# A change to a kernel

A Trainium2 kernel in Tile for eight cores. Each change is traced through the code before it is run; then its result is given, and at the end why.

## The inputs

From the reference program:

~~~python
D_MODEL = 1024
BATCH = 1
SEQ = 256
DEPTH = 2
N_MEM = 256
BLOCK_Q = 128
EPS = 1e-6
ROPE_THETA = 10000.0
DA_HEADS = 4
DA_DIM = 64
DA_QK = DA_HEADS * 2 * DA_DIM
DA_V = DA_HEADS * 2 * DA_DIM
SB_HEADS = 4
SB_DIM = 128
SB_W = SB_HEADS * SB_DIM
GD_HEADS = 4
GD_DIM = 128
GD_W = GD_HEADS * GD_DIM
GD_CONV = 4
GD_CHUNK = 64
N_BRANCH = 3
IN_SPLITS = (DA_QK, DA_QK, DA_V, SB_W, SB_W, SB_W, GD_W, GD_W, GD_W, GD_W, GD_HEADS, GD_HEADS, N_BRANCH * D_MODEL)
D_IN = 2 * DA_QK + DA_V + 3 * SB_W + 4 * GD_W + 2 * GD_HEADS + N_BRANCH * D_MODEL
X_HEADS = 4
X_DIM = 128
X_W = X_HEADS * X_DIM
D_FF_DENSE = 2816
N_EXPERTS = 8
TOP_K = 2
D_FF_EXPERT = 3584
N_DENSE_LAYERS = (DEPTH + 1) // 2
N_MOE_LAYERS = DEPTH // 2
kernel_name = 'hybrid_diff_stickbreak_deltanet_moe'
~~~

The reference program's inputs, by name, type and shape, before any split over the cores:

~~~text
x: bfloat16 [1, 256, 1024]
mem: bfloat16 [1, 256, 1024]
norm_mix: bfloat16 [2, 1024]
w_in: bfloat16 [2, 1024, 8200]
gd_conv: bfloat16 [2, 4, 1536]
lam_q1: bfloat16 [2, 64]
lam_k1: bfloat16 [2, 64]
lam_q2: bfloat16 [2, 64]
lam_k2: bfloat16 [2, 64]
da_subln: bfloat16 [2, 128]
gd_a_log: bfloat16 [2, 4]
gd_dt_bias: bfloat16 [2, 4]
gd_norm: bfloat16 [2, 128]
w_br_a: bfloat16 [2, 512, 1024]
w_br_b: bfloat16 [2, 512, 1024]
w_br_c: bfloat16 [2, 512, 1024]
w_out: bfloat16 [2, 1024, 1024]
norm_x: bfloat16 [2, 1024]
norm_mem: bfloat16 [2, 1024]
w_q_x: bfloat16 [2, 1024, 512]
w_kv_x: bfloat16 [2, 1024, 1024]
w_o_x: bfloat16 [2, 512, 1024]
norm_ffn: bfloat16 [2, 1024]
w_gate_dense: bfloat16 [1, 1024, 2816]
w_up_dense: bfloat16 [1, 1024, 2816]
w_down_dense: bfloat16 [1, 2816, 1024]
w_router: bfloat16 [1, 1024, 8]
w_gate_exp: bfloat16 [1, 8, 1024, 3584]
w_up_exp: bfloat16 [1, 8, 1024, 3584]
w_down_exp: bfloat16 [1, 8, 3584, 1024]
norm_final: bfloat16 [1024]
~~~

## The kernel

This version passes the check below. Parts that the changes do not touch are left out, as marked.

~~~python
import math
import numpy as np
import ml_dtypes
import concourse.bass as bass
import concourse.tile as tile
from concourse import mybir
BF = mybir.dt.bfloat16
F16 = mybir.dt.float16
F32 = mybir.dt.float32
I32 = mybir.dt.int32
A = mybir.AluOpType
AF = mybir.ActivationFunctionType
AX = mybir.AxisListType
ALL = ("core_a", "core_b", "hbm")
GRP = [list(range(8))]
EPS = 1e-6
NEG = -1.0e30
RS128 = 128.0 ** -0.5
def input_shard_spec():
    return {
        "w_br_a": (None, None, ALL),
        "w_br_b": (None, None, ALL),
# ... lines 23 to 36 left out
def _tables():
# ... lines 38 to 46 left out
        same = (i[:, None] // (2 * s)) == (i[None, :] // (2 * s))
# ... lines 48 to 63 left out
    C = np.zeros((128, 256), np.float32)
    S = np.zeros((128, 256), np.float32)
    for p in range(128):
        C[p] = c[:, p % 32]
# ... lines 68 to 70 left out
    t["iota"] = np.tile(np.arange(256, dtype=np.float32)[None], (128, 1))
    t["eye8"] = np.eye(8, dtype=np.float32)
    return t
def kernel(tc, ins, outs):
# ... lines 75 to 82 left out
    def table(name, dt):
        key = (name, dt)
        if key not in tb:
            arr = tabs[name]
            if dt == BF:
                arr = arr.astype(ml_dtypes.bfloat16)
            elif dt == F16:
                arr = arr.astype(np.float16)
            tb[key] = nc.inline_tensor(np.ascontiguousarray(arr), name=f"tab_{name}_{dt.name if hasattr(dt, 'name') else dt}".replace(".", "_"))
        return tb[key]
    from contextlib import ExitStack
    es = ExitStack()
    with es:
        reg = es.enter_context(tc.sbuf_pool(name="reg", bufs=1))
        pp = es.enter_context(tc.psum_pool(name="ps", bufs=4))
        flip = [0]
        def PS(shape, dt=F32, tag=None):
            if tag is None:
                flip[0] ^= 1
                tag = "go"[flip[0]]
            return pp.tile(shape, dt, tag="ps" + tag, name="ps" + tag)
        def PG(shape, dt=F32):
            return PS(shape, dt, "g")
        def PO(shape, dt=F32):
            return PS(shape, dt, "o")
        KB = 1024
        SLOT = 24 * KB
        BYTES = {BF: 2, F16: 2, F32: 4, I32: 4}
        def R(shape, dt, name, off):
            return reg.tile(shape, dt, name=name, offset=off)
        class Area:
            def __init__(self, base, limit):
                self.base, self.cur, self.limit, self.memo = base, base, limit, {}
            def __call__(self, shape, dt, name, tag=None):
                tag = tag or name
# ... lines 118 to 120 left out
                n = (n + 31) // 32 * 32
                if tag not in self.memo:
                    self.memo[tag] = (self.cur, n)
                    self.cur += n
                    assert self.cur <= self.limit, (name, self.cur, self.limit)
                off, size = self.memo[tag]
                assert n <= size, (name, n, size)
                return R(shape, dt, name, off)
        LOW = 7 * SLOT
        TOP = LOW + 39 * KB + 768
        CT = Area(LOW, LOW + 11 * KB)
        MA = Area(LOW + 11 * KB, TOP)
        MIX = Area(5 * SLOT, 7 * SLOT)
        FFA = Area(5 * SLOT, 7 * SLOT)
        agC = MA([128, 8, 296], BF, "agC0", "agC")
        MB = Area(LOW + 11 * KB + 4736, TOP)
        AG = {"agA", "agB", "agC", "agD"}
        class _W:
            cur = MIX
        area = _W()
        def W(shape, dt, name, tag=None):
            if tag in AG and area.cur is not MB or tag == "agC":
                return MA(shape, dt, name, tag)
            return area.cur(shape, dt, name, tag)
        mm = nc.tensor.matmul
        act = nc.scalar.activation
        V = nc.vector
        G = nc.gpsimd
        nc.scalar.preload_act_table_set("natural_log_exp_and_others")
        def after(ins, prev):
            tc.add_manual_dep(ins.ins, prev.ins.name, mybir.DependencyInfo(mybir.DependencyClass.Sync, mybir.DependencyReason.DATA), reason="pace")
        pace = []
        def bulk(out, in_, depth=3):
            d = nc.sync.dma_start(out=out, in_=in_)
            if len(pace) >= depth:
                after(d, pace[-depth])
            pace.append(d)
# ... lines 158 to 160 left out
        U = CT([128, 128], F32, "U")
        lneg = MA([128, 128], F32, "lneg")
        lvl = MA([128, 7, 128], F16, "lvl")
        msb = MA([128, 2, 128], BF, "msb")
        mda = MA([128, 256], BF, "mda")
        rope = MA([128, 512], F32, "rope")
        iota = CT([128, 256], F32, "iota")
        onesb = CT([128, 128], BF, "onesb")
        onesf = CT([128, 256], F32, "onesf")
        onehot = CT([128, 8], F32, "onehot")
        epsc = CT([128, 1], F32, "epsc")
        onec = CT([128, 1], F32, "onec")
        cb = MA([128, 4, 128], BF, "cb")
        rows = R([8, 128], BF, "rows", 4 * SLOT + 12 * KB + 0)
        rowb = R([25, 128], BF, "rowb", 4 * SLOT + 12 * KB + 256)
        rowc = R([24, 128], BF, "rowc", 4 * SLOT + 12 * KB + 512)
        gt = CT([128, 33], F32, "gt")
        gtc = CT([128, 24], F32, "gtc")
        lamv = MIX([128, 4, 2, 64], BF, "lamv")
        lamp = MIX([128, 2, 2, 64], F32, "lamp")
        lams = MIX([128, 2, 2], F32, "lams")
        neglam = MA([128, 2], F32, "neglam")
        subg = MA([128, 2], F32, "subg")
        alog = MA([128, 2, 2], BF, "alog")
        nexpA = MA([128, 2], F32, "nexpA")
        sgn = MA([128, 2, 2], F32, "sgn")
        dtv = MA([128, 2, 2, 2], F32, "dtv")
        gfin = CT([128, 1024], BF, "gfin")
        wr = CT([128, 8], BF, "wr")
        wrf = CT([128, 8], F32, "wrf")
        diag = MA([128, 12, 128], F16, "diag")
        xin = R([128, 2, 1024], BF, "xin", 3 * SLOT)
        memin = R([128, 2, 1024], BF, "memin", 3 * SLOT + 4 * KB)
        memg = [R([128, 8, 256], F16, "memg%d" % l, 3 * SLOT + 8 * KB + l * 4 * KB) for l in range(2)]
        xg0 = R([128, 8, 256], F16, "xg0", 3 * SLOT + 16 * KB)
        xown = R([128, 2, 128], BF, "xown", 3 * SLOT + 20 * KB)
        S = nc.sync
        S.dma_start(out=rows[0:8, :], in_=ins["norm_mix"][0].rearrange("(a p) -> a p", p=128))
        for b in range(2):
            S.dma_start(out=xin[:, b, :], in_=ins["x"][0, b * 128:(b + 1) * 128, :])
        S.dma_start(out=cb[:], in_=table("cb", BF)[:, :].rearrange("p (a q) -> p a q", a=4))
        for s3 in (1, 0, 2):
            S.dma_start(out=rowc[s3 * 4:s3 * 4 + 4, :], in_=ins["gd_conv"][0, :, bass.ds(s3 * 512 + g * 128, 128)])
        for l in range(2):
            G.dma_start(out=alog[:, 0, l:l + 1], in_=ins["gd_a_log"][l:l + 1, bass.ds(g, 1)].to_broadcast([128, 1]))
            G.dma_start(out=alog[:, 1, l:l + 1], in_=ins["gd_dt_bias"][l:l + 1, bass.ds(g, 1)].to_broadcast([128, 1]))
        G.dma_start(out=rowb[0:16, :], in_=ins["norm_mem"][:, :].rearrange("l (a p) -> (l a) p", p=128))
        G.dma_start(out=rowb[16:18, :], in_=ins["da_subln"][:, :])
        G.dma_start(out=rowb[18:20, :], in_=ins["gd_norm"][:, :])
        G.dma_start(out=rowb[20:21, :], in_=ins["norm_mix"][1:2, bass.ds(pid * 128, 128)])
        G.dma_start(out=rowb[21:23, :], in_=ins["norm_x"][:, :])
        G.dma_start(out=rowb[23:25, :], in_=ins["norm_ffn"][:, :])
        V.tensor_copy(identb[:], cb[:, 0, :])
# ... lines 214 to 220 left out
        def load_layer_win(l, base):
            d = {}
            DM = (lambda out, in_: bulk(out, in_, 2)) if l else (lambda out, in_: nc.sync.dma_start(out=out, in_=in_))
            wgd = R([128, 4, 8, 128], BF, f"wgd{l}", base)
            wab = R([128, 8, 8], BF, f"wab{l}", base + 8 * KB)
            wv = R([128, 8, 2, 128], BF, f"wv{l}", base + 8 * KB + 128)
            wsb = R([128, 2, 8, 128], BF, f"wsb{l}", base + 12 * KB + 128)
            wda = R([128, 2, 8, 128], BF, f"wda{l}", base + 16 * KB + 128)
            wga = R([128, 3, 8, 128], BF, f"wga{l}", base + 20 * KB + 128)
            wdsw = R([128, 2, 8, 128], BF, f"wdsw{l}", base + 26 * KB + 128)
            def ld(dst, off):
                DM(out=dst, in_=win[l, :, bass.ds(off, 128)].rearrange("(k p) n -> p k n", p=128))
            for i, o in enumerate((3584, 3072)):
                ld(wgd[:, i], o + g * 128)
            if l == 0:
                nc.sync.dma_start(out=lvl[:], in_=table("lvl", F16)[:, :, :])
            DM(out=wab[:], in_=win[l, :, 5120:5128].rearrange("(k p) n -> p k n", p=128))
            ld(wgd[:, 2], 4096 + g * 128)
            ld(wsb[:, 0], 1536 + g * 128)
            ld(wsb[:, 1], 2048 + g * 128)
            if l == 0:
                nc.sync.dma_start(out=msb[:], in_=table("msb", BF)[hs, :].rearrange("p (b q) -> p b q", b=2))
            ld(wv[:, :, 0, :], 2560 + g * 128)
            ld(wv[:, :, 1, :], 1024 + g * 128)
            if l == 0:
                nc.sync.dma_start(out=rope[:], in_=table("rope", F32)[:, :])
                nc.sync.dma_start(out=mda[:], in_=table("mda", BF)[hs, :])
                for i, nme in enumerate(("lam_q1", "lam_k1", "lam_q2", "lam_k2")):
                    nc.sync.dma_start(out=lamv[:, i], in_=ins[nme][:, :].rearrange("l d -> (l d)").unsqueeze(0).to_broadcast([128, 128]).rearrange("p (l d) -> p l d", l=2))
            ld(wda[:, 0], 0 + g * 128)
            ld(wda[:, 1], 512 + g * 128)
            ld(wgd[:, 3], 4608 + g * 128)
            d.update(wgd=wgd, wab=wab, wv=wv, wsb=wsb, wda=wda, wga=wga, wdsw=wdsw, ldg=lambda: [ld(wga[:, i], 5128 + i * 1024 + pid * 128) for i in range(3)])
            return d
        def load_layer_small(l, base):
            d = {}
            DM = (lambda out, in_: bulk(out, in_, 2)) if l else (lambda out, in_: nc.sync.dma_start(out=out, in_=in_))
            wbr = R([128, 3, 4, 128], BF, f"wbr{l}", base)
            wo = R([128, 8, 128], BF, f"wo{l}", base + 3 * KB)
            wq = R([128, 8, 128], BF, f"wq{l}", base + 5 * KB)
            wox = R([128, 4, 128], BF, f"wox{l}", base + 7 * KB)
            for i, nme in enumerate(("w_br_a", "w_br_b", "w_br_c")):
                DM(out=wbr[:, i], in_=ins[nme][l].rearrange("(k p) n -> p k n", p=128))
            DM(out=wo[:], in_=ins["w_out"][l].rearrange("(k p) n -> p k n", p=128))
            DM(out=wq[:], in_=ins["w_q_x"][l].rearrange("(k p) n -> p k n", p=128))
            DM(out=wox[:], in_=ins["w_o_x"][l].rearrange("(k p) n -> p k n", p=128))
            d.update(wbr=wbr, wo=wo, wq=wq, wox=wox)
            return d
        def load_wkv(l):
            wkv = R([128, 2, 8, 128], BF, f"wkv{l}", 4 * SLOT + 4 * KB + l * 4 * KB)
            for i in range(2):
                nc.sync.dma_start(out=wkv[:, i], in_=ins["w_kv_x"][l, :, bass.ds(i * 512 + g * 128, 128)].rearrange("(k p) n -> p k n", p=128))
            return wkv
        lw[0] = load_layer_win(0, 0)
        V.memset(onesb[:], 1.0)
# ... lines 276 to 281 left out
        lw[0]["ldg"]()
        lw[0].update(load_layer_small(0, 32 * KB))
        S.dma_start(out=xown[:], in_=ins["x"][0, :, bass.ds(pid * 128, 128)].rearrange("(b p) d -> p b d", p=128))
        nc.sync.dma_start(out=memin[:], in_=ins["mem"][0].rearrange("(b p) d -> p b d", p=128))
        wkvs = [load_wkv(0), load_wkv(1)]
        FC = [(0, 128), (128, 128), (256, 96)]
        wfg = R([128, 8, 352], BF, "wfg", 2 * SLOT)
        wfu = R([128, 8, 352], BF, "wfu", 2 * SLOT + 5632)
        wfd = R([128, 3, 1024], BF, "wfd", 2 * SLOT + 11264)
        nc.sync.dma_start(out=wfg[:], in_=ins["w_gate_dense"][0].rearrange("(k p) n -> p k n", p=128))
        nc.sync.dma_start(out=wfu[:], in_=ins["w_up_dense"][0].rearrange("(k p) n -> p k n", p=128))
        for i, (o, n) in enumerate(FC):
            nc.sync.dma_start(out=wfd[0:n, i, :], in_=ins["w_down_dense"][0, o:o + n, :])
        S.dma_start(out=onehot[:], in_=table("eye8", F32)[bass.ds(pid, 1), :].to_broadcast([128, 8]))
        S.dma_start(out=iota[:], in_=table("iota", F32)[:, :])
        S.dma_start(out=gfin[:], in_=ins["norm_final"][:].unsqueeze(0).to_broadcast([128, 1024]))
        S.dma_start(out=wr[:], in_=ins["w_router"][0])
        for l in (1,):
            for s3 in range(3):
                S.dma_start(out=rowc[l * 12 + s3 * 4:l * 12 + s3 * 4 + 4, :], in_=ins["gd_conv"][l, :, bass.ds(s3 * 512 + g * 128, 128)])
        def moe_load(i):
            sl = [4, 3, 2, 0, 1, 5, 6][i]
            a = R([128, 8, 512], BF, f"mg{i}", sl * SLOT)
            b = R([128, 8, 512], BF, f"mu{i}", sl * SLOT + 8 * KB)
            c = R([128, 4, 1024], BF, f"md{i}", sl * SLOT + 16 * KB)
            for q in range(4):
                bulk(a[:, q * 2:q * 2 + 2], ins["w_gate_exp"][0, 0, q * 256:(q + 1) * 256, i * 512:(i + 1) * 512].rearrange("(k p) n -> p k n", p=128))
            for q in range(4):
                bulk(b[:, q * 2:q * 2 + 2], ins["w_up_exp"][0, 0, q * 256:(q + 1) * 256, i * 512:(i + 1) * 512].rearrange("(k p) n -> p k n", p=128))
            for q in range(4):
                bulk(c[:, q], ins["w_down_exp"][0, 0, i * 512 + q * 128:i * 512 + (q + 1) * 128, :])
            mg_.append(a), mu_.append(b), md_.append(c)
        mg_, mu_, md_ = [], [], []
        psg = PG([128, 8], BF)
        nc.tensor.transpose(psg[:], rows[:], identb[0:8, 0:8])
        V.tensor_copy(gt[:, 0:8], psg[:])
        def gains_conv(l):
            ps = PO([128, 24], BF)
            if l == 0:
                nc.tensor.transpose(ps[:, 0:12], rowc[0:12, :], identb[0:12, 0:12])
            else:
                nc.tensor.transpose(ps[:, 0:24], rowc[0:24, :], identb[0:24, 0:24])
            V.tensor_copy(gtc[:, l * 12:l * 12 + 12], ps[:, l * 12:l * 12 + 12])
        def gains_b():
            ps = PO([128, 25], BF)
            nc.tensor.transpose(ps[:], rowb[:], identb[0:25, 0:25])
            V.tensor_copy(gt[:, 8:33], ps[:])
        def gcol(i):
            return gt[:, i:i + 1]
        def rsqrt_act(dst, src, scale):
            act(dst, src, AF.Ln, bias=epsc[:], scale=scale)
            act(dst, dst, AF.Exp, scale=-0.5)
        def sigmoid_act(dst, yc, n=128):
            act(dst, yc, AF.Exp, scale=-1.0)
            act(dst, dst, AF.Ln, bias=onec[0:n])
            act(dst, dst, AF.Exp, scale=-1.0)
        def bcast_rstd(rtok, dst):
            ps = PS([128, 2, 128])
            for b in range(2):
                dg = W([128, 128], F32, "dg", "dg%d" % b)
                V.tensor_scalar(dg[:], identf[:], rtok[:, b:b + 1], None, op0=A.mult)
                mm(ps[:, b, :], onesf[:, 0:128], dg[:], start=True, stop=True)
            V.tensor_copy(dst[:], ps[:].rearrange("p b q -> p (b q)"))
        cnt = [0]
        def exchange(dst, src, pat, kind):
            with tc.collective(replica_groups=GRP, shared_outs=[dst], sems=1) as cc:
                (rs,) = cc.sems
                inc = cc.remote_dma_broadcast_einops(dst, src, remote_sem=rs, **{kind: pat})
                cc.wait_inc(rs, inc, acquire=[dst])
        def dt_prep():
            act(nexpA[:], alog[:, 0, :], AF.Exp)
            V.tensor_scalar(nexpA[:], nexpA[:], -1.0, None, op0=A.mult)
            for l in range(2):
                V.tensor_copy(dtv[:, l, :, 0], alog[:, 1, l:l + 1].to_broadcast([128, 2]))
        def lam_prep():
            G.tensor_tensor(lamp[:], lamv[:, 0:4:2].rearrange("p a l d -> p l a d"), lamv[:, 1:4:2].rearrange("p a l d -> p l a d"), op=A.mult)
            V.tensor_reduce(lams[:], lamp[:], axis=AX.X, op=A.add)
            act(lams[:], lams[:], AF.Exp)
            V.tensor_tensor(neglam[:], lams[:, :, 1], lams[:, :, 0], op=A.subtract)
            LI = [0.8 - 0.6 * math.exp(-0.3 * l) for l in range(2)]
            for l in range(2):
                V.tensor_scalar(neglam[:, l:l + 1], neglam[:, l:l + 1], -LI[l], None, op0=A.add)
                V.tensor_scalar(subg[:, l:l + 1], gcol(24 + l), 1.0 - LI[l], None, op0=A.mult)
        mssq = W([128, 2], F32, "mssq")
        mjunk = R([128, 1024], BF, "mjunk", 4 * SLOT)
        mrt = MA([128, 2], F32, "mrt")
        mrb = W([128, 256], F32, "mrb")
        kT = MA([128, 2, 256], F16, "kT")
        vM = MA([128, 2, 2, 128], F16, "vM")
        def mem_prep():
            for b in range(2):
                act(mjunk[:], memin[:, b, :], AF.Square, accum_out=mssq[:, b:b + 1])
            rsqrt_act(mrt[:], mssq[:], 1.0 / 1024)
            bcast_rstd(mrt, mrb)
            for k in range(8):
                ps = PO([128, 2, 128], BF)
                for b in range(2):
                    nc.tensor.transpose(ps[:, b, :], memin[:, b, k * 128:(k + 1) * 128], identb[:])
                V.tensor_scalar(memg[0][:, k, :], ps[:].rearrange("p b q -> p (b q)"), gcol(8 + k), None, op0=A.mult)
                act(memg[1][:, k, :], ps[:].rearrange("p b q -> p (b q)"), AF.Copy, scale=gcol(16 + k))
        def mem_kv(l):
            w = wkvs[l]
            ps = PS([128, 256])
            for k in range(8):
                mm(ps[:], w[:, 0, k, :], memg[l][:, k, :], start=(k == 0), stop=(k == 7))
            V.tensor_tensor(kT[:, l, :], ps[:], mrb[:], op=A.mult)
            for b in range(2):
                ps = PS([128, 128])
                for k in range(8):
                    mm(ps[:], memg[l][:, k, b * 128:(b + 1) * 128], w[:, 1, k, :], start=(k == 0), stop=(k == 7))
                act(vM[:, l, b, :], ps[:], AF.Copy, scale=mrt[:, b:b + 1])
# ... lines 393 to 395 left out
        xssq = W([128, 2], F32, "xssq")
        xjunk = R([128, 1024], BF, "xjunk", 4 * SLOT + 2 * KB)
        for b in range(2):
            act(xjunk[:], xin[:, b, :], AF.Square, accum_out=xssq[:, b:b + 1])
        for k in range(8):
            ps = PS([128, 2, 128], BF)
            for b in range(2):
                nc.tensor.transpose(ps[:, b, :], xin[:, b, k * 128:(k + 1) * 128], identb[:])
            if k in (2, 5):
                act(xg0[:, k, :], ps[:].rearrange("p b q -> p (b q)"), AF.Copy, scale=gcol(k))
            else:
                V.tensor_scalar(xg0[:, k, :], ps[:].rearrange("p b q -> p (b q)"), gcol(k), None, op0=A.mult)
        rsqrt_act(rt[:], xssq[:], 1.0 / 1024)
        bcast_rstd(rt, rb)
        gains_conv(0)
        def own_x():
            ps = PO([128, 2, 128], BF)
            for b in range(2):
                nc.tensor.transpose(ps[:, b, :], xown[:, b, :], identb[:])
            V.tensor_copy(xs[:], ps[:].rearrange("p b q -> p (b q)"))
        pre = MA([128, 3, 260], F16, "pre")
        V.memset(pre[:, :, 0:4], 0.0)
        qz = MA([128, 2, 128], F16, "qz")
        V.memset(qz[:], 0.0)
        def mixer(l, xall, fill=None, mid=None):
            w = lw[l]
            wgd, wab, wv, wsb, wda, wga, wdsw = (w[n] for n in ("wgd", "wab", "wv", "wsb", "wda", "wga", "wdsw"))
            def xgk(k):
                return xall[:, k, :]
            for s3 in (1, 0, 2):
                for j in range(4):
                    (V if j % 2 and l == 0 else G).tensor_scalar(diag[:, s3 * 4 + j, :], identh[:], gtc[:, l * 12 + s3 * 4 + j:l * 12 + s3 * 4 + j + 1], None, op0=A.mult)
            def proj(wt, pool=PO, own=False):
                ps = pool([128, 128 if own else 256])
                for k in range(8):
                    mm(ps[:], wt[:, k, :], xgk(k)[:, hs] if own else xgk(k), start=(k == 0), stop=(k == 7))
                return ps
            yc = [W([128, 256], F32, "yc%d" % i) for i in range(3)]
            sg = [W([128, 256], F32, "sc%d" % i) for i in range(3)]
            def conv(i):
                ps = proj(wgd[:, i], PG)
                V.tensor_tensor(pre[:, i, 4:260], ps[:], rb[:], op=A.mult)
                s3 = (1, 0, 2)[i]
                pc = PG([128, 256])
                for j in range(4):
                    mm(pc[:], diag[:, s3 * 4 + j, :], pre[:, i, 1 + j:257 + j], start=(j == 0), stop=(j == 3))
                V.tensor_scalar(yc[i][:], pc[:], -44.0, None, op0=A.max)
            def l2n(i):
                y = yc[i]
                V.tensor_tensor(y[:], y[:], sg[i][:], op=A.mult)
                sq = W([128, 256], BF, "sq%d" % i)
                V.tensor_tensor(sq[:], y[:], y[:], op=A.mult)
                psn = PG([128, 256])
                mm(psn[:], onesb[:], sq[:], start=True, stop=True)
                rsqrt_act(sg[i][:], psn[:], 1.0)
            conv(0)
            ab2 = W([128, 8, 2], BF, "ab2")
            V.tensor_copy(ab2[:], wab[:, :, bass.ds(g, 2, 4)])
            psab = PG([128, 2, 2])
            for b in range(2):
                for k in range(8):
                    mm(psab[:, b, :], xgk(k)[:, b * 128:(b + 1) * 128], ab2[:, k, :], start=(k == 0), stop=(k == 7))
            sigmoid_act(sg[0][:], yc[0][:])
            yab = W([128, 2, 2], F32, "yab")
            sab = W([128, 2, 2], F32, "sab")
# ... lines 461 to 465 left out
            act(sab[:], sab[:], AF.Ln, bias=onec[:])
            V.scalar_tensor_tensor(sab[:], yab[:], 0.0, sab[:], op0=A.max, op1=A.add)
            gc = W([128, 2], F32, "gc")
            V.tensor_scalar(gc[:], sab[:, :, 0], nexpA[:, l:l + 1], None, op0=A.mult)
# ... lines 470 to 473 left out
            l2n(0)
            psj = PG([128, 2])
            mm(psj[:, 0:1], U[:], gc[:, 0:1], start=True, stop=True)
            mm(psj[:, 1:2], onesf[:, 0:128], gc[:, 0:1], start=True, stop=False)
            mm(psj[:, 1:2], U[:], gc[:, 1:2], start=False, stop=True)
            bj = W([128, 2], F32, "bj")
            V.scalar_tensor_tensor(bj[:], sab[:, :, 1], -1.0, psj[:], op0=A.mult, op1=A.subtract)
            psE = PG([128, 3, 128])
            mm(psE[:, 0, :], gbc[:, 0, :], U[:], start=True, stop=False)
            mm(psE[:, 0, :], identb[:], mtri, start=False, stop=True)
# ... lines 484 to 488 left out
            E = W([128, 3, 128], F32, "E")
            act(E[:, 0:2, :], psE[:, 0:2, :], AF.Exp, bias=bj[:, 0:1])
            act(E[:, 2, :], psE[:, 2, :], AF.Exp, bias=bj[:, 1:2])
            kn = W([128, 256], F16, "kn")
            V.tensor_tensor(kn[:], yc[0][:], sg[0][:], op=A.mult)
            psG = PG([128, 3, 128])
            mm(psG[:, 0:2, :], kn[:, 0:128], kn[:], start=True, stop=True)
            mm(psG[:, 2, :], kn[:, 128:256], kn[:, 128:256], start=True, stop=True)
            NT = W([128, 3, 128], F16, "NT")
            V.scalar_tensor_tensor(NT[:], psG[:], -1.0, E[:], op0=A.mult, op1=A.mult)
            NTd = NT[:, 0:3:2, :]
            TT = W([128, 2, 128], F16, "TTa")
# ... lines 501 to 503 left out
            for k in range(6):
                (V if k == 0 else G).tensor_tensor(NTm[:, k], NTd, lvl[:, k + 1:k + 2, :].to_broadcast([128, 2, 128]), op=A.mult)
            sigmoid_act(sg[1][:], yc[1][:])
            l2n(1)
            qn = W([128, 256], F16, "qn")
            V.scalar_tensor_tensor(qn[:], yc[1][:], RS128, sg[1][:], op0=A.mult, op1=A.mult)
            conv(2)
            sigmoid_act(sg[2][:], yc[2][:])
            vT = W([128, 256], F16, "vT")
            V.tensor_tensor(vT[:], yc[2][:], sg[2][:], op=A.mult)
            pst = PG([128, 2, 128], F16)
            for b in range(2):
                nc.tensor.transpose(pst[:, b, :], TT[:, b, :], identh[:])
            T = W([128, 2, 128], F16, "Ta")
            V.tensor_copy(T[:], pst[:])
            def ev(dst, ps):
                V.tensor_copy(dst[:, 0, :], ps[:, 0, :])
                act(dst[:, 1, :], ps[:, 1, :], AF.Copy)
            for k in range(6):
                psX = PG([128, 2, 128])
                for b in range(2):
                    mm(psX[:, b, :], NTm[:, k, b, :], T[:, b, :], start=True, stop=True)
                X = W([128, 2, 128], F16, "X", "X%d" % (k % 2))
# ... lines 527 to 537 left out
                if k < 5:
                    T = W([128, 2, 128], F16, "T", "T%s" % ("b" if k % 2 == 0 else "a"))
                    ev(T, psT)
                TT = W([128, 2, 128], F16, "TT", "TT%s" % ("b" if k % 2 == 0 else "a"))
# ... lines 542 to 550 left out
            AT = W([128, 3, 128], F16, "AT")
# ... lines 552 to 706 left out
        def send_x(gi, dt, tag):
            snd = CT([128, 132], F32, "snd" + tag, "snd")
            act(snd[:, 0:128].bitcast(dt), xs[:], AF.Copy, scale=gcol(gi))
            V.tensor_tensor(sqx[:], xs[:], xs[:], op=A.mult)
            ps = PS([128, 2])
            for b in range(2):
                mm(ps[:, b:b + 1], sqx[:, b * 128:(b + 1) * 128], onesb[:, 0:1], start=True, stop=True)
            V.memset(snd[:, 130:132], 0.0)
            V.tensor_copy(snd[:, 128:130], ps[:])
            rcv = W([128, 8, 132], F32, "rcv" + tag, "agC")
            exchange(rcv[:], snd[:], "R p f -> S p R f", "repeat")
            ss = W([128, 2], F32, "ss")
            V.tensor_reduce(ss[:], rcv[:, :, 128:130].rearrange("p r b -> p b r"), axis=AX.X, op=A.add)
            rsqrt_act(rt[:], ss[:], 1.0 / 1024)
            return rcv[:, :, 0:128].bitcast(dt)
        def xattn(l, rcv, dt):
            w = lw[l]
            psq = PS([128, 128])
            for k in range(8):
                mm(psq[:], w["wq"][:, k, :], rcv[:, k, hs], start=(k == 0), stop=(k == 7))
            qx = W([128, 128], dt, "qx%d" % l, "qx")
            V.tensor_copy(qx[:], psq[:])
            psS = PS([128, 256])
            mm(psS[:], qx[:], kT[:, l, :], start=True, stop=True)
            scl = W([128, 1], F32, "scl")
            V.tensor_scalar(scl[:], rt[:, bass.ds(half, 1)], RS128, None, op0=A.mult)
            mx = W([128, 1], F32, "mxx")
            V.tensor_reduce(mx[:], psS[:], axis=AX.X, op=A.max)
            V.scalar_tensor_tensor(mx[:], mx[:], -1.0, scl[:], op0=A.mult, op1=A.mult)
            pe = W([128, 256], F32, "pex")
            sm = W([128, 1], F32, "smx")
            act(pe[:], psS[:], AF.Exp, bias=mx[:], scale=scl[:], accum_out=sm[:])
            V.reciprocal(sm[:], sm[:])
            pn = W([128, 256], F16, "pn")
            V.tensor_scalar(pn[:], pe[:], sm[:], None, op0=A.mult)
            pst = PS([128, 2, 128], F16)
            for b in range(2):
                nc.tensor.transpose(pst[:, b, :], pn[:, b * 128:(b + 1) * 128], identh[:])
            pT = W([128, 2, 128], F16, "pT")
            V.tensor_copy(pT[:], pst[:])
            pso = PS([128, 128])
            for b in range(2):
                mm(pso[:], vM[:, l, b, :], pT[:, b, :], start=(b == 0), stop=(b == 1))
            ox = W([128, 128], F16, "ox")
            V.tensor_copy(ox[:], pso[:])
            oxg = W([128, 8, 128], F16, "oxg", "agA")
            exchange(oxg[:], ox[:], "R p f -> S p R f", "repeat")
            psx = PS([128, 2, 128])
            for h in range(4):
                mm(psx[:], w["wox"][:, h, :], oxg[:, 2 * h:2 * h + 2, :], start=(h == 0), stop=(h == 3))
            V.tensor_tensor(xs[:], xs[:], psx[:].rearrange("p b q -> p (b q)"), op=A.add)
        def ffn0(rcv):
            bcast_rstd(rt, rb)
            hid = W([128, 3, 256], BF, "hid")
            for i, (o, n) in enumerate(FC):
                pg = PS([128, 256])
                pu = PS([128, 256])
                for k in range(8):
                    mm(pg[0:n, :], wfg[:, k, o:o + n], rcv[:, k, :], start=(k == 0), stop=(k == 7))
                for k in range(8):
                    mm(pu[0:n, :], wfu[:, k, o:o + n], rcv[:, k, :], start=(k == 0), stop=(k == 7))
                gN = W([128, 256], F32, "gN", "gN%d" % (i % 2))
                uN = W([128, 256], F32, "uN", "uN%d" % (i % 2))
                V.tensor_tensor(gN[0:n, :], pg[0:n, :], rb[0:n, :], op=A.mult)
                V.tensor_scalar(gN[0:n, :], gN[0:n, :], -44.0, None, op0=A.max)
                gS = W([128, 256], F32, "gS", "gS%d" % (i % 2))
                sigmoid_act(gS[0:n, :], gN[0:n, :], n)
                V.tensor_tensor(gN[0:n, :], gN[0:n, :], gS[0:n, :], op=A.mult)
                V.tensor_tensor(uN[0:n, :], pu[0:n, :], rb[0:n, :], op=A.mult)
                V.tensor_tensor(hid[0:n, i, :], gN[0:n, :], uN[0:n, :], op=A.mult)
            part = W([128, 8, 256], BF, "part", "agB")
            for d in range(0, 8, 2):
                ps = PS([128, 2, 256])
                for dd in range(2):
                    for i, (o, n) in enumerate(FC):
                        mm(ps[:, dd, :], wfd[0:n, i, (d + dd) * 128:(d + dd + 1) * 128], hid[0:n, i, :], start=(i == 0), stop=(i == 2))
                if d % 4 == 0:
                    V.tensor_copy(part[:, d:d + 2, :], ps[:])
                else:
                    act(part[:, d:d + 2, :], ps[:], AF.Copy)
            rp = W([128, 8, 256], BF, "rp", "agA")
            exchange(rp[:], part[:], "R p S f -> S p R f", "rearrange")
            ps = PS([128, 256])
            for r in range(8):
                mm(ps[:], identb[:], rp[:, r, :], start=(r == 0), stop=(r == 7))
            V.tensor_tensor(xs[:], xs[:], ps[:], op=A.add)
        def fill0():
            own_x()
            mem_prep()
            mem_kv(0)
            mem_kv(1)
        def mid0():
            gains_b()
            lam_prep()
        dt_prep()
        mixer(0, xg0[:], fill0, mid0)
        gains_conv(1)
        V.tensor_copy(wrf[:], wr[:])
        lw[1] = load_layer_win(1, 0)
        lw[1]["ldg"]()
        lw[1].update(load_layer_small(1, 32 * KB))
        rcv = send_x(29, F16, "x0")
        xattn(0, rcv, F16)
        rcv = send_x(31, F16, "f0")
        moe_load(0)
        moe_load(1)
        area.cur = FFA
        ffn0(rcv)
        moe_load(2)
        rcv = send_x(28, BF, "m1")
        bcast_rstd(rt, rb)
        area.cur = MIX
        mixer(1, rcv)
        rcv2 = send_x(30, BF, "x1")
        xattn(1, rcv2, BF)
        area.cur = MB
        for i in range(3, 7):
            moe_load(i)
        x2g = W([128, 256], F32, "x2g")
        V.tensor_scalar(x2g[:], xs[:], gcol(32), None, op0=A.mult)
        x2h = W([128, 256], BF, "x2h")
        G.tensor_copy(x2h[:], x2g[:])
        V.tensor_tensor(sqx[:], xs[:], xs[:], op=A.mult)
        snd = CT([128, 148], F32, "sndm", "snd2")
        V.memset(snd[:, 146:148], 0.0)
        psr = PS([128, 2, 9])
        for b in range(2):
            mm(psr[:, b, 0:8], x2g[:, b * 128:(b + 1) * 128], wrf[:], start=True, stop=True)
            mm(psr[:, b, 8:9], sqx[:, b * 128:(b + 1) * 128], onesb[:, 0:1], start=True, stop=True)
        V.tensor_copy(snd[:, 128:146], psr[:].rearrange("p b e -> p (b e)"))
        pst = PS([128, 2, 128], BF)
        for b in range(2):
            nc.tensor.transpose(pst[:, b, :], x2h[:, b * 128:(b + 1) * 128], identb[:])
        act(snd[:, 0:128].bitcast(BF), pst[:].rearrange("p b q -> p (b q)"), AF.Copy)
        rcm = W([128, 8, 148], F32, "rcm", "agC")
        exchange(rcm[:], snd[:], "R p f -> S p R f", "repeat")
        psxt = PS([128, 2, 128])
        for b in range(2):
            nc.tensor.transpose(psxt[:, b, :], xs[:, b * 128:(b + 1) * 128], identf[:])
# ... lines 846 to 853 left out
        for b in range(2):
            V.max(m8[:, b, :], lgs[:, b, :])
        le = W([128, 2, 8], F32, "le")
        V.tensor_tensor(le[:], lgs[:], onehot[:].unsqueeze(1).to_broadcast([128, 2, 8]), op=A.mult)
        l1 = W([128, 2], F32, "l1")
        V.tensor_reduce(l1[:], le[:], axis=AX.X, op=A.add)
        cw = W([128, 6, 2], F32, "cw")
        V.tensor_tensor(cw[:, 0, :], m8[:, :, 1], m8[:, :, 0], op=A.subtract)
        act(cw[:, 0, :], cw[:, 0, :], AF.Exp)
        V.tensor_scalar(cw[:, 1, :], cw[:, 0, :], 1.0, None, op0=A.add)
        V.reciprocal(cw[:, 1, :], cw[:, 1, :])
        V.tensor_tensor(cw[:, 0, :], cw[:, 0, :], cw[:, 1, :], op=A.mult)
        V.tensor_tensor(cw[:, 1, :], cw[:, 1, :], cw[:, 0, :], op=A.subtract)
        V.tensor_tensor(cw[:, 2, :], l1[:], m8[:, :, 0], op=A.is_ge)
        V.tensor_tensor(cw[:, 3, :], l1[:], m8[:, :, 1], op=A.is_ge)
        V.tensor_tensor(cw[:, 1, :], cw[:, 1, :], cw[:, 2, :], op=A.mult)
        V.tensor_tensor(cw[:, 1, :], cw[:, 1, :], cw[:, 0, :], op=A.add)
        V.tensor_tensor(cw[:, 1, :], cw[:, 1, :], cw[:, 3, :], op=A.mult)
        V.tensor_tensor(cw[:, 4, :], rt[:], cw[:, 3, :], op=A.mult)
        psp = PS([128, 4])
        sel = cw[:, 3, :]
        mm(psp[:, 0:1], U[:], sel[:, 0:1], start=True, stop=True)
        mm(psp[:, 1:2], onesf[:, 0:128], sel[:, 0:1], start=True, stop=False)
        mm(psp[:, 1:2], U[:], sel[:, 1:2], start=False, stop=True)
        mm(psp[:, 2:3], onesf[:, 0:128], sel[:, 0:1], start=True, stop=False)
        mm(psp[:, 2:3], onesf[:, 0:128], sel[:, 1:2], start=False, stop=True)
        pos = W([128, 2], F32, "pos")
        V.tensor_scalar(pos[:], psp[:, 0:2], -1.0, None, op0=A.add)
        cnti = W([128, 1], I32, "cnti")
        V.tensor_copy(cnti[:], psp[:, 2:3])
        mpart = W([128, 8, 2, 128], BF, "mpart")
        def moe_block(blk):
            P = W([128, 2, 128], F16, "P")
            Pw = W([128, 2, 128], F16, "Pw")
            for b in range(2):
                V.tensor_scalar(P[:, b, :], iota[:, blk * 128:(blk + 1) * 128], pos[:, b:b + 1], cw[:, 4, b:b + 1], op0=A.is_equal, op1=A.mult)
                V.tensor_scalar(Pw[:, b, :], iota[:, blk * 128:(blk + 1) * 128], pos[:, b:b + 1], cw[:, 1, b:b + 1], op0=A.is_equal, op1=A.mult)
            hg = W([128, 8, 128], BF, "hg")
            for kk in range(2):
                ps = PS([128, 4, 128])
                for k4 in range(4):
                    k = kk * 4 + k4
                    for b in range(2):
                        mm(ps[:, k4, :], rcm[:, k, 0:128].bitcast(BF)[:, b * 128:(b + 1) * 128], P[:, b, :], start=(b == 0), stop=(b == 1))
                (V.tensor_copy if kk == 0 else G_copy)(hg[:, kk * 4:kk * 4 + 4, :], ps[:])
            pst = PS([128, 2, 128], F16)
            for b in range(2):
                nc.tensor.transpose(pst[:, b, :], Pw[:, b, :], identh[:])
            PwT = W([128, 2, 128], F16, "PwT")
            V.tensor_copy(PwT[:], pst[:])
            hidm = W([128, 28, 128], BF, "hidm")
            for i in range(7):
                pg = PO([128, 4, 128])
                pu = PO([128, 4, 128])
                for f in range(4):
                    for k in range(8):
                        mm(pg[:, f, :], mg_[i][:, k, f * 128:(f + 1) * 128], hg[:, k, :], start=(k == 0), stop=(k == 7))
                for f in range(4):
                    for k in range(8):
                        mm(pu[:, f, :], mu_[i][:, k, f * 128:(f + 1) * 128], hg[:, k, :], start=(k == 0), stop=(k == 7))
                sg = W([128, 512], F32, "sg", "sg%d" % (i % 2))
                yg = W([128, 512], F32, "yg", "yg")
                V.tensor_scalar(yg[:], pg[:].rearrange("p f t -> p (f t)"), -44.0, None, op0=A.max)
                sigmoid_act(sg[:], yg[:])
                G.tensor_tensor(sg[:], sg[:], yg[:], op=A.mult)
                V.tensor_tensor(hidm[:, i * 4:i * 4 + 4, :].rearrange("p f t -> p (f t)"), sg[:], pu[:].rearrange("p f t -> p (f t)"), op=A.mult)
            psy = [PG([128, 512]), PG([128, 512])]
            for i in range(7):
                for f in range(4):
                    for n in range(2):
                        mm(psy[n][:], hidm[:, i * 4 + f, :], md_[i][:, f, n * 512:(n + 1) * 512], start=(i == 0 and f == 0), stop=(i == 6 and f == 3))
            y = W([128, 1024], BF, "y", "hg")
            V.tensor_copy(y[:, 0:512], psy[0][:])
            act(y[:, 512:1024], psy[1][:], AF.Copy)
            for b in range(2):
                for n in range(2):
                    ps = PS([128, 4, 128])
                    mm(ps[:].rearrange("p f t -> p (f t)"), PwT[:, b, :], y[:, n * 512:(n + 1) * 512], start=True, stop=True)
                    dst = mpart[:, n * 4:n * 4 + 4, b, :]
                    if blk == 0:
                        (V.tensor_copy if n == 0 else G_copy)(dst, ps[:])
                    else:
                        V.tensor_tensor(dst, dst, ps[:], op=A.add)
        def G_copy(o, i):
            act(o, i, AF.Copy)
        moe_block(0)
        cv = nc.values_load(cnti[0:1, 0:1], min_val=0, max_val=256)
        with tc.If(cv > 128):
            moe_block(1)
        nc.scalar.preload_act_table_set("natural_log_exp_and_others")
        rpm = R([128, 8, 2, 128], BF, "rpm", 0)
        exchange(rpm[:].rearrange("p r b f -> p r (b f)"), mpart[:].rearrange("p r b f -> p r (b f)"), "R p S f -> S p R f", "rearrange")
        ps = PS([128, 256])
        for r in range(8):
            mm(ps[:], identb[:], rpm[:, r].rearrange("p b f -> p (b f)"), start=(r == 0), stop=(r == 7))
        V.tensor_tensor(xtok[:].rearrange("p b f -> p (b f)"), xtok[:].rearrange("p b f -> p (b f)"), ps[:], op=A.add)
        fs = CT([128, 132], F32, "fs", "snd")
        V.memset(fs[:, 130:132], 0.0)
        G.tensor_copy(fs[:, 0:128].bitcast(BF), xtok[:].rearrange("p b f -> p (b f)"))
        fj = W([128, 2, 128], F32, "fj")
        fss = W([128, 2], F32, "fss")
        for b in range(2):
            act(fj[:, b, :], xtok[:, b, :], AF.Square, accum_out=fss[:, b:b + 1])
        V.tensor_copy(fs[:, 128:130], fss[:])
        fr = R([128, 8, 132], F32, "fr", 8 * KB)
        exchange(fr[:], fs[:], "R p f -> S p R f", "repeat")
        V.tensor_reduce(fss[:], fr[:, :, 128:130].rearrange("p r b -> p b r"), axis=AX.X, op=A.add)
        rsqrt_act(rt[:], fss[:], 1.0 / 1024)
        fo = R([128, 2, 1024], BF, "fo", 16 * KB)
        for b in range(2):
            V.scalar_tensor_tensor(fo[:, b, :].rearrange("p (r f) -> p r f", r=8), fr[:, :, b * 64:(b + 1) * 64].bitcast(BF), rt[:, b:b + 1], gfin[:].rearrange("p (r f) -> p r f", r=8), op0=A.mult, op1=A.mult)
            nc.sync.dma_start(out=out[0, b * 128:(b + 1) * 128, :], in_=fo[:, b, :])
~~~

## The check

Each version is built for the chip and then run in the instruction-level simulator with its race detector on. The run must end, and the outputs must be finite and agree with the reference within bounds. A version can fail by a data race, a semaphore race, a deadlock, NaN or inf, wrong values, a read of memory that it has not written, or a refusal by the build. The simulator fills memory that was never written with NaN and refuses most reads of bytes that still belong to an earlier tile. Tile gives a tile its slot at its first write; tiles of one tag take their slots in the order in which the code first writes them, while other ready work may be reordered; a deadlock over slots is found when the kernel is built. The race detector takes semaphore waits and drains, with what follows from them, as order. Queue order serves between TensorE's matmuls and transposes, except in the row-tile case below; on another engine it does not order a compute instruction's write after an earlier compute instruction's read, whatever the distance. It also counts as data races, when nothing orders them, two engines on one PSUM bank and 32-partition quadrant, reads included; two matmuls from different row tiles of one tiling mode into one bank and quadrant; and two Pool instructions in which different Q7 cores both read or both write the same 16 partitions, the cores being counted from each operand's start partition. A wait on an engine's compute instruction covers its earlier compute instructions. Most reads of SBUF or PSUM bytes last written under another tensor's name are refused, padding included.

## Change 1, to the kernel above

~~~diff
--- before.py
+++ after.py
@@ -189,6 +189,7 @@
         wr = CT([128, 8], BF, "wr")
         wrf = CT([128, 8], F32, "wrf")
         diag = MA([128, 12, 128], F16, "diag")
+        XA = Area(MA.memo["diag"][0], MA.memo["diag"][0] + 3 * KB)
         xin = R([128, 2, 1024], BF, "xin", 3 * SLOT)
         memin = R([128, 2, 1024], BF, "memin", 3 * SLOT + 4 * KB)
         memg = [R([128, 8, 256], F16, "memg%d" % l, 3 * SLOT + 8 * KB + l * 4 * KB) for l in range(2)]
@@ -300,7 +301,7 @@
             for s3 in range(3):
                 S.dma_start(out=rowc[l * 12 + s3 * 4:l * 12 + s3 * 4 + 4, :], in_=ins["gd_conv"][l, :, bass.ds(s3 * 512 + g * 128, 128)])
         def moe_load(i):
-            sl = [4, 3, 2, 0, 1, 5, 6][i]
+            sl = [4, 3, 2, 0, 5, 6, 1][i]
             a = R([128, 8, 512], BF, f"mg{i}", sl * SLOT)
             b = R([128, 8, 512], BF, f"mu{i}", sl * SLOT + 8 * KB)
             c = R([128, 4, 1024], BF, f"md{i}", sl * SLOT + 16 * KB)
@@ -805,6 +806,7 @@
         lw[1] = load_layer_win(1, 0)
         lw[1]["ldg"]()
         lw[1].update(load_layer_small(1, 32 * KB))
+        area.cur = XA
         rcv = send_x(29, F16, "x0")
         xattn(0, rcv, F16)
         rcv = send_x(31, F16, "f0")
@@ -813,15 +815,19 @@
         area.cur = FFA
         ffn0(rcv)
         moe_load(2)
+        area.cur = XA
         rcv = send_x(28, BF, "m1")
+        area.cur = MIX
         bcast_rstd(rt, rb)
-        area.cur = MIX
         mixer(1, rcv)
+        moe_load(3)
+        area.cur = XA
         rcv2 = send_x(30, BF, "x1")
+        moe_load(4)
+        moe_load(5)
         xattn(1, rcv2, BF)
         area.cur = MB
-        for i in range(3, 7):
-            moe_load(i)
+        moe_load(6)
         x2g = W([128, 256], F32, "x2g")
         V.tensor_scalar(x2g[:], xs[:], gcol(32), None, op0=A.mult)
         x2h = W([128, 256], BF, "x2h")
@@ -882,64 +888,72 @@
         cnti = W([128, 1], I32, "cnti")
         V.tensor_copy(cnti[:], psp[:, 2:3])
         mpart = W([128, 8, 2, 128], BF, "mpart")
-        def moe_block(blk):
+        def moe_gather(blk):
             P = W([128, 2, 128], F16, "P")
             Pw = W([128, 2, 128], F16, "Pw")
             for b in range(2):
                 V.tensor_scalar(P[:, b, :], iota[:, blk * 128:(blk + 1) * 128], pos[:, b:b + 1], cw[:, 4, b:b + 1], op0=A.is_equal, op1=A.mult)
-                V.tensor_scalar(Pw[:, b, :], iota[:, blk * 128:(blk + 1) * 128], pos[:, b:b + 1], cw[:, 1, b:b + 1], op0=A.is_equal, op1=A.mult)
             hg = W([128, 8, 128], BF, "hg")
             for kk in range(2):
-                ps = PS([128, 4, 128])
+                ps = PO([128, 4, 128])
                 for k4 in range(4):
                     k = kk * 4 + k4
                     for b in range(2):
                         mm(ps[:, k4, :], rcm[:, k, 0:128].bitcast(BF)[:, b * 128:(b + 1) * 128], P[:, b, :], start=(b == 0), stop=(b == 1))
                 (V.tensor_copy if kk == 0 else G_copy)(hg[:, kk * 4:kk * 4 + 4, :], ps[:])
-            pst = PS([128, 2, 128], F16)
+            for b in range(2):
+                V.tensor_scalar(Pw[:, b, :], iota[:, blk * 128:(blk + 1) * 128], pos[:, b:b + 1], cw[:, 1, b:b + 1], op0=A.is_equal, op1=A.mult)
+            pst = PG([128, 2, 128], F16)
             for b in range(2):
                 nc.tensor.transpose(pst[:, b, :], Pw[:, b, :], identh[:])
             PwT = W([128, 2, 128], F16, "PwT")
             V.tensor_copy(PwT[:], pst[:])
-            hidm = W([128, 28, 128], BF, "hidm")
+            return hg, PwT
+        def moe_ffn(blk, hg, PwT, C):
+            hidm = W([128, 28, C], BF, "hidm")
             for i in range(7):
-                pg = PO([128, 4, 128])
-                pu = PO([128, 4, 128])
+                pg = PO([128, 4, C])
+                pu = PO([128, 4, C])
                 for f in range(4):
                     for k in range(8):
-                        mm(pg[:, f, :], mg_[i][:, k, f * 128:(f + 1) * 128], hg[:, k, :], start=(k == 0), stop=(k == 7))
+                        mm(pg[:, f, :], mg_[i][:, k, f * 128:(f + 1) * 128], hg[:, k, 0:C], start=(k == 0), stop=(k == 7))
                 for f in range(4):
                     for k in range(8):
-                        mm(pu[:, f, :], mu_[i][:, k, f * 128:(f + 1) * 128], hg[:, k, :], start=(k == 0), stop=(k == 7))
-                sg = W([128, 512], F32, "sg", "sg%d" % (i % 2))
-                yg = W([128, 512], F32, "yg", "yg")
-                V.tensor_scalar(yg[:], pg[:].rearrange("p f t -> p (f t)"), -44.0, None, op0=A.max)
-                sigmoid_act(sg[:], yg[:])
-                G.tensor_tensor(sg[:], sg[:], yg[:], op=A.mult)
-                V.tensor_tensor(hidm[:, i * 4:i * 4 + 4, :].rearrange("p f t -> p (f t)"), sg[:], pu[:].rearrange("p f t -> p (f t)"), op=A.mult)
-            psy = [PG([128, 512]), PG([128, 512])]
+                        mm(pu[:, f, :], mu_[i][:, k, f * 128:(f + 1) * 128], hg[:, k, 0:C], start=(k == 0), stop=(k == 7))
+                sg = W([128, 4, C], F32, "sg", "sg%d" % (i % 2))
+                act(sg[:], pg[:], AF.Silu)
+                V.tensor_tensor(hidm[:, i * 4:i * 4 + 4, :], sg[:], pu[:], op=A.mult)
+            psy = [PG([C, 512]), PG([C, 512])]
             for i in range(7):
                 for f in range(4):
                     for n in range(2):
                         mm(psy[n][:], hidm[:, i * 4 + f, :], md_[i][:, f, n * 512:(n + 1) * 512], start=(i == 0 and f == 0), stop=(i == 6 and f == 3))
-            y = W([128, 1024], BF, "y", "hg")
+            y = W([C, 1024], BF, "y")
             V.tensor_copy(y[:, 0:512], psy[0][:])
             act(y[:, 512:1024], psy[1][:], AF.Copy)
-            for b in range(2):
-                for n in range(2):
-                    ps = PS([128, 4, 128])
-                    mm(ps[:].rearrange("p f t -> p (f t)"), PwT[:, b, :], y[:, n * 512:(n + 1) * 512], start=True, stop=True)
+            for n in range(2):
+                for b in range(2):
+                    ps = PO([128, 4, 128])
+                    mm(ps[:].rearrange("p f t -> p (f t)"), PwT[0:C, b, :], y[:, n * 512:(n + 1) * 512], start=True, stop=True)
                     dst = mpart[:, n * 4:n * 4 + 4, b, :]
                     if blk == 0:
-                        (V.tensor_copy if n == 0 else G_copy)(dst, ps[:])
+                        (V.tensor_copy if b == 0 else G_copy)(dst, ps[:])
                     else:
                         V.tensor_tensor(dst, dst, ps[:], op=A.add)
         def G_copy(o, i):
             act(o, i, AF.Copy)
-        moe_block(0)
         cv = nc.values_load(cnti[0:1, 0:1], min_val=0, max_val=256)
-        with tc.If(cv > 128):
-            moe_block(1)
+        hg, PwT = moe_gather(0)
+        with tc.If(cv > 96) as cond:
+            nc.scalar.preload_act_table_set("silu_and_others")
+            moe_ffn(0, hg, PwT, 128)
+            with tc.If(cv > 128):
+                nc.scalar.preload_act_table_set("silu_and_others")
+                hg2, PwT2 = moe_gather(1)
+                moe_ffn(1, hg2, PwT2, 128)
+        with cond.Else():
+            nc.scalar.preload_act_table_set("silu_and_others")
+            moe_ffn(0, hg, PwT, 96)
         nc.scalar.preload_act_table_set("natural_log_exp_and_others")
         rpm = R([128, 8, 2, 128], BF, "rpm", 0)
         exchange(rpm[:].rearrange("p r b f -> p r (b f)"), mpart[:].rearrange("p r b f -> p r (b f)"), "R p S f -> S p R f", "rearrange")
~~~

### Trace

1. Hunks in order.
- `XA` is a new `Area` over `diag`'s 3 KiB in `MA`.
- The `moe_load` slot list becomes `[4, 3, 2, 0, 5, 6, 1]`.
- `area.cur = XA` is set around the layer-0 `send_x`/`xattn`, around `send_x(28...)`, and from `send_x(30...)` through `xattn(1...)`.
- `moe_load(3)` to `(5)` move earlier; `moe_load(6)` stays after `xattn(1)`.
- `moe_block` splits into `moe_gather` and `moe_ffn(..., C)`. Tag `yg` goes and `y` gets its own tag. `AF.Silu` replaces the Exp/Ln/Exp chain. PSUM tags become fixed `PO`/`PG`.
- The control flow becomes `If(cv > 96)`, a nested `If(cv > 128)` and an `Else` with C=96, with table preloads.

2. Does `XA` hold what is put in it? `diag` is 12·128·2 = 3072 bytes. Under `XA`, `rcv` (tag `agC`) and `oxg` (tag `agA`) go to `MA`, because `area.cur is not MB`. The rest, in bytes: `ss` 32, `qx` 256, `scl` 32, `mxx` 32, `pex` 1024, `smx` 32, `pn` 512, `pT` 512, `ox` 256. The sum is 2688, below 3072. `bcast_rstd` makes `dg`, 512 bytes each, but it runs after `area.cur = MIX`, or in `ffn0` under `FFA`. The space assert holds.

3. Are `diag`'s bytes right when read? Mixer 0 writes and reads `diag`; `XA` tiles then overwrite it. Mixer 1 starts with `(V if j % 2 and l == 0 else G).tensor_scalar(diag[:, s3 * 4 + j, :], ...)` for s3 in 1, 0, 2 and j in 0..3. That covers rows 4-7, 0-3 and 8-11, all twelve, before `conv` reads any. So the last writer before each read is under the name `diag`. No stale or foreign byte is read.

4. Can returning to `diag` after overlapping tiles cost order or a slot? `diag` is one tile made once, with accesses in both mixers, while `ss`, `qx` and the others fall between them at a fixed `offset`. If the builder held `diag`'s bytes until its last accessor, `ss` would wait on mixer 1, which waits on `xattn(0)`: a cycle. If fixed-offset tiles are ordered by overlapping accesses, it is an ordinary WAR/WAW chain. The printed passing lines overlay old tiles with new ones (`FFA` on `MIX`, `MB` on `MA`) but in these two show no return to an old tile. The Trainium skill does not say how an explicit offset is treated. This remains the main risk and is not a demonstrated fault.

5. Do the moved expert loads overwrite live weights? Slot 0 is bytes 0-24K: `wgd1`, `wab1`, `wv1`, `wsb1`, `wda1` and the start of `wga1`, all mixer operands. `moe_load(3)` follows `mixer(1, rcv)` in program order. Slots 5 and 6 are `MIX`; after mixer 1, `send_x` and `xattn` allocate in `XA`, `MA` or `CT`. `sqx` and `xs` are declared in unseen lines, but the earlier kernel also filled slots 5 and 6 before using `sqx`. Slot 1 is 24K-48K and holds `wbr1`, `wo1`, `wq1` and `wox1` (32K-40K). `xattn(1)` reads `wq` and `wox`, and `moe_load(6)` follows it. Appends still run 0..6, so `mg_[i]` matches its data.

6. Does `bulk` pacing form a cycle? Each load depends on `pace[-depth]`, always an earlier DMA. `moe_load(3)` needs mixer 1's reads, which need earlier exchanges only. `moe_load(4)` and `(5)` need mixer 1's `MIX` readers. Nothing before them needs these weights.

7. Does `MB` still fit? `yg` (2048 bytes) is removed and a separate `y` (1024·2 = 2048) is added. `hidm` is first made with C=128, 7168 bytes; the C=96 call needs 5376, within the memo. `sg` stays 2048 per tag, and 1536 at C=96. The net growth is zero.

8. Are the C=96 shapes legal? `pg` is [128,4,96] fp32, 1536 bytes in one bank. Its matmuls take K=128, N=96. `psy` has lhsT `hidm` [128,96], giving [96,512], exactly one bank. The scatter uses `PwT[0:96, b, :]` and `y` [96,512], K=96 from partition 0, as the third `FC` chunk in `ffn0` already does. The `Else` runs only when cv ≤ 96, so selected positions are 0..95 and no token is dropped. Between 97 and 128, C=128 runs; above that, block 1 adds into `mpart`.

9. Is `mpart` complete on each path? Block 0 writes all four (n, b) pieces, with `V.tensor_copy` for b=0 and ScalarE for b=1. `rpm` still lies in slot 0, over `mg3`, read earlier by the expert matmuls.

10. PSUM use: `moe_gather` takes two `PO` and one `PG`; `moe_ffn` takes fourteen `PO` in turn, two `PG` held to the end, then four `PO`. Each tag has four buffers and every tile is evacuated without needing a later one. `psy`'s two chains lie in separate banks, so interleaved `n` does not clear a partial sum.

11. Operands of the activation change: `act(sg[:], pg[:], AF.Silu)` reads PSUM on ScalarE into SBUF. `V.tensor_tensor(hidm..., sg[:], pu[:])` has one PSUM input. The removed Pool multiply and `yg` take only their own dependency with them. Silu is listed by the Trainium skill among the ScalarE functions; its set name `silu_and_others` is not confirmed there, a small build risk. Copy sits in every set, so `G_copy` is served. The natural-log set is preloaded again before `rsqrt_act`.

12. What of `hg2` and `PwT2`? `moe_gather(1)` makes them at the offsets of `hg` and `PwT`, whose `Else` readers come later in the text. At run time the branches exclude each other, and the first `moe_ffn` in the taken branch has read both before the rewrite. Values are sound. Allocation meets the same question as step 4: a release tied to all readers, `Else` included, would block `hg2`. The printed lines do not settle that.

13. `Else` directly follows its `If`. `cv` is loaded after `cnti` is written, before the gather, and nothing writes `cnti` again.

14. Weighing: shapes, space, table order, weight lifetimes and path coverage close. The riskiest new access is mixer 1's rewrite of `diag` over `XA` tiles. The full twelve-row `tensor_scalar` loop closes it for data, while slot accounting stays open, with `hg2` alongside. If anything fails, a build-time slot deadlock would be met first. No printed line forces it, so a pass is forecast with moderate confidence.

Verdict before the run: it passes the check (chance of passing: 62 in 100).

### Result

The version deadlocked.

~~~text
concourse.bass_interp.DeadlockException: Deadlock detected!
Tile wox1_1073 (needed by I-1079, InstDMACopy from kernel.py::154) is waiting for a slot of tag 'offset=39936 bytes=1024 bufs=1 align_bytes=32' of pool 'reg' (bufs=1); all of that tag's slots are held by wox0_242.
Tile ss_1093 (needed by I-1094, InstTensorReduce from kernel.py::720) is waiting for a slot of tag 'offset=194624 bytes=32 bufs=1 align_bytes=32' of pool 'reg' (bufs=1); live tiles on the bytes of that tag's free slots: diag_174.
Tile qx0_1106 (needed by I-1107, InstTensorCopy from kernel.py::729) is waiting for a slot of tag 'offset=194656 bytes=256 bufs=1 align_bytes=32' of pool 'reg' (bufs=1); live tiles on the bytes of that tag's free slots: diag_174.
Tile mg2_1333 (needed by I-1336, InstDMACopy from kernel.py::154) is waiting for a slot of tag 'offset=49152 bytes=8192 bufs=1 align_bytes=32' of pool 'reg' (bufs=1); live tiles on the bytes of that tag's free slots: wfg_257, wfu_258.
If the tiles on a line above must be live at the same time, raise bufs= for their tag or give some of them another tag.
If tiles on the same bytes must be live at the same time, give one of them other bytes, for example with offset= or a larger ring window.
Core 0, ins I-1095, InstActivation from kernel.py::333 deadlocked waiting for instruction I-1094, InstTensorReduce from kernel.py::720 to complete in instruction I-1095
Core 0, ins I-1096, InstActivation from kernel.py::334 deadlocked waiting for instruction I-1095, InstActivation from kernel.py::333 to complete in instruction I-1096
Core 0, ins I-1109, InstMatmult from kernel.py::731 deadlocked waiting for instruction I-1107, InstTensorCopy from kernel.py::729 to complete in instruction I-1109
Core 0, ins I-1111, InstTensorScalarPtr from kernel.py::733 deadlocked waiting for instruction I-1096, InstActivation from kernel.py::334 to complete in instruction I-1111
[cut]
~~~

## Trying a fix

Step 4 found it: ss_1093 and qx0_1106 want bytes of diag_174, which mixer(1) still uses; mixer(1) waits on them. wox1_1073 and mg2_1333 wait behind. Step 12 names the same slip: hg2 and PwT2 precede Else readers of hg and PwT. Rebind diag; move block 1 after Else.

~~~diff
--- before.py
+++ after.py
@@ -820,4 +820,5 @@
         area.cur = MIX
         bcast_rstd(rt, rb)
+        diag = MA([128, 12, 128], F16, "diag1", "diag")
         mixer(1, rcv)
         moe_load(3)
@@ -948,11 +949,11 @@
             nc.scalar.preload_act_table_set("silu_and_others")
             moe_ffn(0, hg, PwT, 128)
-            with tc.If(cv > 128):
-                nc.scalar.preload_act_table_set("silu_and_others")
-                hg2, PwT2 = moe_gather(1)
-                moe_ffn(1, hg2, PwT2, 128)
         with cond.Else():
             nc.scalar.preload_act_table_set("silu_and_others")
             moe_ffn(0, hg, PwT, 96)
+        with tc.If(cv > 128):
+            nc.scalar.preload_act_table_set("silu_and_others")
+            hg2, PwT2 = moe_gather(1)
+            moe_ffn(1, hg2, PwT2, 128)
         nc.scalar.preload_act_table_set("natural_log_exp_and_others")
         rpm = R([128, 8, 2, 128], BF, "rpm", 0)
~~~

Mixer 0's diag now ends with mixer 0, and diag1 is first written after the last use of the XA tiles made before it. Both arms' readers of hg and PwT precede block 1, whose sum into mpart is unchanged. No area grows: diag1 reuses the diag memo. The risks left are the Silu table set, the C=96 arm, and any fault behind the first deadlock. Chance of passing: 77 in 100.

The patched version passed the check.

The run confirms that the patched version builds and passes; it was not run on a chip. For the check the patch cures the fault, since the rebinding gives each mixer its own `diag` tile. Moving block 1 behind the join was not tested alone, so it is not proven that `hg2` and `PwT2` would have blocked. It gives up the nesting: `cv > 128` is now tested on every path. `XA` and the 96-column arm stay.

## Why change 1 failed

The rule, from the message and the settled behaviour of tiles placed by offset: overlapping tiles are first written in program order, each after the last use of the tiles written earlier on its bytes, and a rewrite starts no new tile. In the kernel before the change no other printed tile that mixer 1 depends on lay on the bytes of `diag`: the printed tiles laid over them are those of `MB`, made only after mixer 1.

On a chip. The build stops while the instructions are being ordered, so no program exists and nothing reaches a chip.

On a chip. The build stops while the instructions are being ordered, so no program exists and nothing reaches a chip.

The trace in hindsight. Step 4 posed the right cycle and then left the choice open between it and "an ordinary WAR/WAW chain". Step 14 kept slot accounting open but set the deadlock aside with "No printed line forces it", which is false: `diag` is created by a single `MA([128, 12, 128], F16, "diag")` and accessed again in mixer 1, so its release follows mixer 1. The printed overlay of `FFA` on `MIX`, which passed, lays new tiles on bytes whose old tiles are finished.

Step 3 answered a different question, who wrote the bytes and not when the tile dies, so its result could not close the slot question. Step 2's sum of 2688 bytes holds; space was not the fault.

Step 12 asked the same question of `hg2` and `PwT2`. The message names neither, and no run tested them alone. In the patched version block 1 follows both arms, so the question no longer arises.

To carry over. When a change lays new tiles on the bytes of an existing fixed-offset tile, find that tile's last accessor in the whole program, not its last use before the overlay. If that accessor depends on the overlaying tiles, the slots deadlock; let each use period make its own tile, or give the new tiles other bytes.
